# A change to a kernel

A Trainium2 kernel in raw Bass. Each change is traced through the code before it is run; then its result is given, and at the end why.

## The inputs

From the reference program:

~~~python
D_MODEL = 1024
BATCH = 1
SEQ = 1024
DEPTH = 2
DEC_BATCH = 8
DEC_SEQ = 1
PAST_LEN = 4096
PAGE_SIZE = 128
N_A_LAYERS = DEPTH // 2
N_B_LAYERS = DEPTH - N_A_LAYERS
HEAD_DIM = 64
A_GROUPS = ((128, 1), (512, 4), (2048, 16))
N_GROUPS = len(A_GROUPS)
A_HEADS = D_MODEL // (2 * HEAD_DIM)
B_HEADS = D_MODEL // HEAD_DIM
B_KV_HEADS = 2
B_WINDOW = 128
D_FF = 2816
CONV_W = 3
ROPE_THETA = 10000.0
EPS = 1e-6
BLOCK = 128
kernel_name = "yoco_dilated_swa_sink_convffn_step"
_drawn_inputs = setup_inputs
def setup_inputs(seed: int = 0) -> dict:
    key = jax.random.key(seed)
    ks = iter(jax.random.split(key, 40))
    def nrm(shape, scale):
        return scale * jax.random.normal(next(ks), shape, jnp.float32)
    def gain(shape):
        return 1.0 + 0.05 * jax.random.normal(next(ks), shape, jnp.float32)
    def a_cache(window):
        return nrm((N_A_LAYERS, DEC_BATCH, 2, min(window, PAST_LEN), A_HEADS, HEAD_DIM), 1.0)
    tap_bias = (jnp.arange(CONV_W) == CONV_W - 1).astype(jnp.float32)[None, :, None]
    return {
        "x_prompt": nrm((BATCH, SEQ, D_MODEL), 1.0),
        "x_sample": nrm((DEC_BATCH, DEC_SEQ, D_MODEL), 1.0),
        "cache_a_kv_w128": a_cache(A_GROUPS[0][0]),
        "cache_a_kv_w512": a_cache(A_GROUPS[1][0]),
        "cache_a_kv_w2048": a_cache(A_GROUPS[2][0]),
        "cache_b_kv": nrm((DEC_BATCH, 2, min(B_WINDOW, PAST_LEN), B_KV_HEADS, HEAD_DIM), 1.0),
        "state_ffn_conv": nrm((DEPTH, DEC_BATCH, CONV_W - 1, 2 * D_FF), 1.0),
        "attn_norm_g": gain((DEPTH, D_MODEL)),
        "ffn_norm_g": gain((DEPTH, D_MODEL)),
        "a_w_in": nrm((N_A_LAYERS, D_MODEL, 3 * N_GROUPS * A_HEADS * HEAD_DIM), D_MODEL ** -0.5),
        "a_q_norm_g": gain((N_A_LAYERS, N_GROUPS, HEAD_DIM)),
        "a_k_norm_g": gain((N_A_LAYERS, N_GROUPS, HEAD_DIM)),
        "a_w_out": nrm((N_A_LAYERS, A_HEADS * HEAD_DIM, D_MODEL), (A_HEADS * HEAD_DIM) ** -0.5),
        "b_kv_norm_g": gain((D_MODEL,)),
        "b_w_kv": nrm((D_MODEL, 2 * B_KV_HEADS * HEAD_DIM), D_MODEL ** -0.5),
        "b_k_norm_g": gain((HEAD_DIM,)),
        "b_w_q": nrm((N_B_LAYERS, D_MODEL, B_HEADS * HEAD_DIM), D_MODEL ** -0.5),
        "b_q_norm_g": gain((N_B_LAYERS, HEAD_DIM)),
        "b_sinks": nrm((N_B_LAYERS, B_HEADS), 1.0),
        "b_w_out": nrm((N_B_LAYERS, B_HEADS * HEAD_DIM, D_MODEL), (B_HEADS * HEAD_DIM) ** -0.5),
        "ffn_w_up": nrm((DEPTH, D_MODEL, 2 * D_FF), D_MODEL ** -0.5),
        "ffn_conv_w": nrm((DEPTH, CONV_W, 2 * D_FF), 0.3) + tap_bias,
        "ffn_conv_b": nrm((DEPTH, 2 * D_FF), 0.02),
        "ffn_w_down": nrm((DEPTH, D_FF, D_MODEL), D_FF ** -0.5),
    }
def setup_inputs(seed=0):
    import zlib
    import numpy as np
    out = dict(_drawn_inputs(seed))
    spreads = {}
    factors = {'a_q_norm_g': 7.068, 'b_q_norm_g': 8.0, 'b_sinks': 7.785}
    for name, (base, spread) in spreads.items():
        noise = np.random.default_rng([zlib.crc32(name.encode()), seed]).standard_normal(out[name].shape)
        drawn = base * np.exp(spread * noise) if base else spread * noise
        out[name] = __import__('jax').numpy.asarray(drawn.astype(out[name].dtype))
    for name, factor in factors.items():
        out[name] = (out[name] * factor).astype(out[name].dtype)
    return out
~~~

## The kernel

This version passes the check below. Parts that the changes do not touch are left out, as marked.

~~~python
from contextlib import ExitStack
import numpy as np
import concourse.bass as bass
from concourse import mybir
F32 = mybir.dt.float32
F32R = mybir.dt.float32r
BF16 = mybir.dt.bfloat16
ALU = mybir.AluOpType
ACT = mybir.ActivationFunctionType
AX_X = mybir.AxisListType.X
P = 128
D = 1024
KC = D // P
SEQ = 1024
NS = 8
T = SEQ + NS
NT = 3
TH = T // NT
# ... lines 19 to 25 left out
B_CHUNKS = 8
# ... lines 27 to 29 left out
RING = 3
BODY = 6
A_CHUNKS = 36
NTILE = SEQ // P
U_QKV = RING
U_AOUT = U_QKV + A_CHUNKS
U_FFN0 = U_AOUT + 4
FFN_TURNS = FC // 2
FFN_UNITS = 6 * FFN_TURNS
U_KV = U_FFN0 + FFN_UNITS
U_BQ = U_KV + 2
U_BOUT = U_BQ + B_CHUNKS
U_FFN1 = U_BOUT + 8
U_END = U_FFN1 + FFN_UNITS
C_ID, C_ONES, C_BLK, C_ROT, C_E64, C_E128 = 0, 128, 256, 384, 512, 520
C_MQ, C_MK = 528, 1040
C_COS, C_SIN = 1552, 1552 + T
C_END = C_SIN + T
CUR, PREV_A, BOTH, PREV_B = range(4)
def shape_constants():
# ... lines 50 to 61 left out
    for n, v in enumerate(valid):
        m = np.where(v, 0.0, MASKED)
        c[:, C_MQ + n * P:C_MQ + (n + 1) * P] = m
        c[:, C_MK + n * P:C_MK + (n + 1) * P] = m.T
# ... lines 66 to 68 left out
    c[:, C_COS:C_COS + T] = np.cos(ang.astype(np.float64))
    c[:, C_SIN:C_SIN + T] = np.sin(ang.astype(np.float64))
# ... lines 71 to 102 left out
def build(nc, a, outs):
    with ExitStack() as ctx:
        def sb(name, shape, dt=F32):
            return ctx.enter_context(nc.sbuf_tensor(name, shape, dt))
        def sem(name):
            return ctx.enter_context(nc.semaphore(name))
        hT = sb("hT", [P, KC, T])
        xh = sb("xh", [P, KC, T], F32R)
        xl = sb("xl", [P, KC, T], F32R)
        w_raw = sb("w_raw", [P, RING, 1024])
        w_hi = sb("w_hi", [P, RING, 1024], F32R)
        w_lo = sb("w_lo", [P, RING, 1024], F32R)
        f_hi = sb("f_hi", [P, 2, T], F32R)
        f_lo = sb("f_lo", [P, 2, T], F32R)
        cst = sb("cst", [P, 528])
        rope = sb("rope", [P, 2, T])
# ... lines 119 to 123 left out
        rinv = sb("rinv", [P, T])
        norm_g = sb("norm_g", [P, 5, KC])
# ... lines 126 to 130 left out
        sink8 = sb("sink8", [2, B_CHUNKS])
        sink = sb("sink", [2, B_CHUNKS])
# ... lines 133 to 139 left out
        ones = cst[:, C_ONES:C_ONES + P]
        blk = cst[:, C_BLK:C_BLK + P]
        rot = cst[:, C_ROT:C_ROT + P]
        def carve(*sizes):
            at, views = 0, []
            for s in sizes:
                views.append(arena[:, at:at + s])
                at += s
            assert at <= ARENA, at
            return views
        scratch = nc.dram_tensor("scratch", [46, P, T], F32).ap()
# ... lines 151 to 155 left out
        h_set = sem("h_set")
# ... lines 157 to 159 left out
        gains_set = sem("gains_set")
        tab_turned = sem("tab_turned")
        tab_set = sem("tab_set")
        w_landed = [sem(f"w_landed{i}") for i in range(RING)]
        hi_ready = sem("hi_ready")
        lo_ready = sem("lo_ready")
        w_used = sem("w_used")
# ... lines 167 to 172 stand in the diff
        third_full = sem("third_full")
        acc_evac = sem("acc_evac")
        ssq_ready = sem("ssq_ready")
        rot_ready = sem("rot_ready")
        ln_done = sem("ln_done")
        r_ready = sem("r_ready")
        rot_used = sem("rot_used")
# ... lines 180 to 183 left out
        h_added = sem("h_added")
# ... lines 185 to 243 left out
        def unit_at(u0, m=0, i=0):
            assert m % RING == 0
            if m:
                return u0 % RING, u0 + m * i, u0 // RING + (m // RING) * i
            return u0 % RING, u0, u0 // RING
        def load(sp, src, u0, m=0, i=0):
            slot, u, _ = unit_at(u0, m, i)
            sp.wait_ge(lo_ready, u - RING + 1)
            sp.dma_start(w_raw[:, slot, :].rearrange("p (k n) -> p k n", n=src.shape[-1]), src) \
                .then_inc(w_landed[slot], 16)
        def split_hi(act, u0, m=0, i=0):
            slot, u, use = unit_at(u0, m, i)
            act.wait_ge(w_landed[slot], 16 * use)
            act.wait_ge(w_used, u - RING + 1)
            act.copy(w_hi[:, slot, :], w_raw[:, slot, :]).then_inc(hi_ready, 1)
        def split_ahead(act, u0, m=0, i=0):
            if m or u0 + 2 < U_END:
                split_hi(act, u0 + 2, m, i)
        def split_lo(pool, u0, m=0, i=0):
            slot, u, _ = unit_at(u0, m, i)
            pool.wait_ge(hi_ready, u + 1)
            pool.tensor_tensor(w_lo[:, slot, :], w_raw[:, slot, :], w_hi[:, slot, :].bitcast(F32),
                               ALU.subtract).then_inc(lo_ready, 1)
        def units_pool(pool, u0, u1):
            loops = (u1 - u0) // RING
            with pool.Fori(0, loops) as i:
                for e in range(RING):
                    split_lo(pool, u0 + e, RING, i)
            for u in range(u0 + RING * loops, u1):
                split_lo(pool, u)
        def product(pe, out, whi, wlo, ahi, alo, first, last):
# ... lines 275 to 280 stand in the diff
            return acc[:, 3 * (n % 2):3 * (n % 2) + 3, 0:TH]
        def wcols(w, c, width=P):
            return w.rearrange("(k p) (c n) -> p k c n", p=P, n=width)[:, :, c, :]
        w_in = a["a_w_in"].rearrange("l k n -> (l k) n")
        w_aout = a["a_w_out"].rearrange("l k n -> (l k) n")
        w_q = a["b_w_q"].rearrange("l k n -> (l k) n")
        w_bout = a["b_w_out"].rearrange("l k n -> (l k) n")
        xs = carve(1024, 1024, 512, 512, 1024, 1024)
# ... lines 289 to 292 left out
        def rows_in_sp(sp):
            sp.dma_start(cst[:], a["consts"][:, 0:528]).then_inc(ident_in, 16)
            for n in range(NTILE + 1):
                if n >= 2:
                    sp.wait_ge(x_turned, n - 1)
                if n < NTILE:
# ... lines 299 to 301 left out
                if n == 1:
                    for u in range(U_QKV, U_QKV + 3):
                        load(sp, wcols(w_in, u - U_QKV), u)
        def tables_sp(sp):
            gains = [a["attn_norm_g"][0], a["ffn_norm_g"][0], a["b_kv_norm_g"], a["attn_norm_g"][1],
                     a["ffn_norm_g"][1]]
            for n, g in enumerate(gains):
                sp.dma_start(norm_rows[KC * n:KC * n + KC, :], g.rearrange("(k p) -> k p", p=P)).then_inc(tab_in, 16)
# ... lines 310 to 336 left out
        head_rows, norm_rows = arena[0:46, 7168:7296], arena[0:5 * KC, 7296:7424]
        sink_rows = arena[0:B_CHUNKS, 7424:7426]
        def rows_in_pe(pe):
            pe.wait_ge(ident_in, 16)
            for n in range(NTILE + 1):
                pe.wait_ge(x_in[n % 2], 16 * (n // 2 + 1))
                if n >= 3:
                    pe.wait_ge(h_set, 2 * (n - 3) + 2)
                rows = P if n < NTILE else NS
                for c in range(KC):
# ... lines 347 to 351 left out
            pe.transpose(aux[:, 1, 64:64 + 5 * KC], norm_rows, ident[0:5 * KC, 0:5 * KC])
            pe.transpose(aux[0:2, 1, 128:128 + B_CHUNKS], sink_rows, ident[0:B_CHUNKS, 0:B_CHUNKS]) \
# ... lines 354 to 370 left out
        def rows_in_dve(v):
            v.memset(head_rows, 1.0).then_inc(gain_rows_set, 1)
            for n in range(NTILE + 1):
                v.wait_ge(x_turned, n + 1)
                rows = P if n < NTILE else NS
                for b in range(2):
                    v.tensor_copy(hT[:, 4 * b:4 * b + 4, P * n:P * n + rows],
                                  acc[:, (2 * n + b) % 6, :].rearrange("p (c n) -> p c n", n=P)[:, :, 0:rows]) \
                        .then_inc(h_set, 1)
            v.wait_ge(gains_turned, 1)
            v.tensor_copy(head_g[:], aux[:, 1, 0:46]).then_inc(gains_set, 1)
            v.tensor_copy(norm_g[:].rearrange("p n k -> p (n k)"), aux[:, 1, 64:64 + 5 * KC]).then_inc(gains_set, 1)
            v.tensor_copy(sink[:], aux[0:2, 1, 128:128 + B_CHUNKS]).then_inc(gains_set, 1)
# ... lines 384 to 391 left out
        def consts_dve(v):
# ... lines 393 to 398 left out
            for h in range(2):
                v.tensor_scalar(sel[:, h, :], ones[0:2, :], cst[0:2, C_ID + h:C_ID + h + 1], None, ALU.mult) \
                    .then_inc(const_set, 1)
            v.wait_ge(gains_set, 3)
            v.tensor_scalar(sink8[:], sink[:], 1.0 / SCALE, None, ALU.mult).then_inc(const_set, 1)
            v.wait_ge(const_set, 7)
            for h in range(2):
                half = HD * (1 - h)
                v.tensor_copy(sel_den[:, h, half:half + HD], sel[:, h, half:half + HD].bitcast(F32)) \
                    .then_inc(const_set, 1)
# ... lines 409 to 443 stand in the diff
            for k in range(KC):
                if k >= 2:
                    lo(k - 2)
                    v.wait_ge(n_lo, 8 * n + k - 1)
                v.scalar_tensor_tensor(xf_n[k % 2], hT[:, k, :], norm_g[:, n, k:k + 1], rinv[:],
                                       ALU.mult, ALU.mult).then_inc(n_x, 1)
            lo(KC - 2)
            lo(KC - 1)
        CH = 2
        CH_B = CH + A_CHUNKS
        Q_B = 24
        qg, sq_p, rr, ob0, ob1, t1b, t2b, lnb = carve(T, T, T, T, T, 2 * TH, 2 * TH, 2 * TH)
        outb = [ob0, ob1]
        def third(x, t):
            return x[:, TH * t:TH * t + TH]
        def counts_pe(pe):
            pe.sem_inc(w_used, RING)
            pe.sem_inc(third_full, 2 * CH)
# ... lines 462 to 468 stand in the diff
                pe.wait_ge(acc_evac, 3 * c - 3)
# ... lines 470 to 477 stand in the diff
        def proj_aux(pe, c, q, t):
            pe.wait_ge(acc_evac, 3 * c + t + 1)
            pe.wait_ge(ln_done, 3 * q + t)
            pe.matmul(aux[:, 0, 0:TH], blk, third(sq_p, t), start=True, stop=True).then_inc(ssq_ready, 1)
            pe.wait_ge(rot_used, 3 * q + t)
            pe.matmul(aux[:, 1, 0:TH], rot, third(qg, t), start=True, stop=True).then_inc(rot_ready, 1)
        def proj_evac(act, c, k, u0, m, i, t, gain):
            _, u, _ = unit_at(u0, m, i)
            if t < NT - 1:
                act.wait_ge(third_full, 2 * c + t + 1)
            else:
                act.wait_ge(w_used, u + 1)
            act.wait_ge(chunk_out, 3 * c + t - 2)
            if gain is not None:
                act.activation(third(sq_p, t), acc_set(k)[:, t, :], ACT.Square)
                act.activation(third(qg, t), acc_set(k)[:, t, :], ACT.Copy, scale=gain).then_inc(acc_evac, 1)
            else:
                act.copy(third(qg, t), acc_set(k)[:, t, :]).then_inc(acc_evac, 1)
        def proj_stat(act, q, t):
            s = third(lnb, t % 2)
            act.wait_ge(ssq_ready, 3 * q + t + 1)
            act.wait_ge(r_ready, 3 * q + t)
            act.activation(s, aux[:, 0, 0:TH], ACT.Ln, bias=eps[:], scale=1.0 / HD).then_inc(ln_done, 1)
            act.wait_ge(ln_done, 3 * q + t + 1)
            act.activation(third(rr, t), s, ACT.Exp, scale=-0.5).then_inc(r_ready, 1)
        def proj_dve(v, c, k, q, t):
            v.wait_ge(acc_evac, 3 * c + t + 1)
            if t == 0:
                v.wait_ge(stored[k], 8 * (c - k) - 16)
            if q is None:
# ... lines 508 to 510 left out
            v.wait_ge(chunk_out, 3 * c + t)
            v.tensor_tensor(s1, third(qg, t), third(rope[:, 0, :], t), ALU.mult).then_inc(qk_step, 1)
            v.wait_ge(rot_ready, 3 * q + t + 1)
            v.tensor_tensor(s2, aux[:, 1, 0:TH], third(rope[:, 1, :], t), ALU.mult).then_inc(rot_used, 1)
            v.wait_ge(qk_step, 2 * (3 * q + t) + 1)
            v.wait_ge(rot_used, 3 * q + t + 1)
            v.tensor_tensor(s1, s1, s2, ALU.add).then_inc(qk_step, 1)
# ... lines 518 to 529 stand in the diff
                        step(lambda: main(e + 1, BODY, i, t), lambda: aux_of(e, BODY, i, t))
            for n in range(3 * BODY + 1, A_CHUNKS):
# ... lines 532 to 540 stand in the diff
                if t == 0:
# ... lines 542 to 548 stand in the diff
                    for t in range(NT):
                        proj_dve(v, CH + e + BODY * i, e % 2, e + BODY * i, t)
            with v.Fori(0, 12 // BODY) as i:
                for e in range(BODY):
                    for t in range(NT):
                        proj_dve(v, CH + 24 + e + BODY * i, e % 2, None, t)
        def store_chunk(sp, c, k, to):
            sp.wait_ge(chunk_out, 3 * c + 3)
            sp.dma_start(to, outb[k]).then_inc(stored[k], 16)
        def proj_a_sp(sp):
            with sp.Fori(0, A_CHUNKS // BODY - 1) as i:
                for e in range(BODY):
                    load(sp, wcols(w_in, e + 3 + BODY * i), U_QKV + 3 + e, BODY, i)
                    store_chunk(sp, CH + e + BODY * i, e % 2, scratch[e + BODY * i])
            for n in range(A_CHUNKS - BODY, A_CHUNKS):
                if n + 3 < A_CHUNKS:
                    load(sp, wcols(w_in, n + 3), U_QKV + n + 3)
                else:
                    load(sp, wcols(w_aout, n + 3 - A_CHUNKS, 2 * P), U_QKV + n + 3)
# ... lines 568 to 583 stand in the diff
            split_ahead(act, U_KV)
            for t in range(NT):
                proj_evac(act, CH_B, 0, U_KV, 0, 0, t, head_g[:, 36:37])
            split_ahead(act, U_KV + 1)
# ... lines 588 to 594 stand in the diff
                    if n:
                        proj_stat(act, Q_B + n, t)
                    proj_evac(act, CH_B + 2 + n, n % 2, U_BQ + n, 0, 0, t, head_g[:, 38 + n:39 + n])
            for t in range(NT):
                proj_stat(act, Q_B + B_CHUNKS, t)
        def proj_b_dve(v):
            for t in range(NT):
# ... lines 602 to 608 stand in the diff
        def proj_b_sp(sp):
            for n in range(2 + B_CHUNKS):
                if n + 3 < 2 + B_CHUNKS:
                    load(sp, wcols(w_q, n + 1), U_KV + n + 3)
                else:
                    load(sp, wcols(w_bout, n + 3 - 2 - B_CHUNKS), U_KV + n + 3)
                store_chunk(sp, CH_B + n, n % 2, scratch[A_CHUNKS + n])
        ADDED = {"a": 0, 0: KC, "b": KC + KC * FFN_TURNS, 1: 2 * KC + KC * FFN_TURNS}
        def out_main(pe, n, k, u0, half, kcs, last_of_unit):
            slot, u, _ = unit_at(u0)
            pe.wait_ge(lo_ready, u + 1)
            w1 = w_hi[:, slot, :].rearrange("p (k n) -> p k n", k=kcs)
            w2 = w_lo[:, slot, :].rearrange("p (k n) -> p k n", k=kcs)
            for t in range(NT):
                for j in range(kcs):
                    mm = product(pe, acc_set(k)[:, t, :], w1[:, j, P * half:P * half + P],
                                 w2[:, j, P * half:P * half + P], third(xh[:, j, :], t), third(xl[:, j, :], t),
                                 j == 0, j == kcs - 1)
            mm.then_inc(w_used if last_of_unit else res_full, 1)
        def add_to_h(v, n, k):
            v.tensor_tensor(thirds(hT[:, n, :]), thirds(hT[:, n, :]), acc_set(k), ALU.add).then_inc(h_added, 1)
        def aout_pe(pe):
            pe.wait_ge(ZA.fin, 1)
            for n in range(KC):
                if n >= 2:
                    pe.wait_ge(h_added, n - 1)
                out_main(pe, n, n % 2, U_AOUT + n // 2, n % 2, 4, n % 2 == 1)
# ... lines 636 to 641 stand in the diff
                    v.wait_ge(res_full, n // 2 + 1)
# ... lines 643 to 648 stand in the diff
                if n >= 2:
                    pe.wait_ge(h_added, ADDED["b"] + n - 1)
                out_main(pe, n, n % 2, U_BOUT + n, 0, KC, True)
# ... lines 652 to 661 stand in the diff
        u_ext, c_out = [ug, uv], [cg, cv]
        UPS = 4 * FFN_TURNS
        CONV_STEPS = 4
        TURN_STEPS = 4 * CONV_STEPS
        LAST = FFN_TURNS - 1
        class Turn:
            def __init__(self, l, i, last):
                self.l, self.i, self.last = l, i, last
                self.m = 0 if last else 6
                self.off = 6 * i if last else 0
                self.ii = 0 if last else i
                self.unit0 = [U_FFN0, U_FFN1][l]
                self.up = UPS * l + 4 * i
                self.added = ADDED[l] + KC * i
                self.res = 4 + 7 * FFN_TURNS * l + 7 * i
                self.f = 2 * FFN_TURNS * l + 2 * i
                self.steps = TURN_STEPS * FFN_TURNS * l + CONV_STEPS + TURN_STEPS * i
                self.d0 = 4 if last else 5
            def unit(self, o):
                return self.unit0 + self.off + o, self.m, self.ii
            def no(self, o):
                return unit_at(*self.unit(o))[1]
        def turns(eng, l, body, *extra):
# ... lines 685 to 699 stand in the diff
        def ffn_turn_pe(pe, z):
            pe.wait_ge(h_added, z.added - 1)
            up_pe(pe, z.unit(1), 1)
            pe.wait_ge(h_added, z.added)
            pe.wait_ge(up_evac, z.up + 1)
            up_pe(pe, z.unit(2), 0)
            pe.wait_ge(up_evac, z.up + 2)
            up_pe(pe, z.unit(3), 1)
            if not z.last:
                pe.wait_ge(up_evac, z.up + 3)
                up_pe(pe, z.unit(4), 0)
            k0 = 0 if z.last else 1
            slots = [unit_at(*z.unit(z.d0 + e))[0] for e in range(2)]
            pe.wait_ge(lo_ready, z.no(z.d0 + 1) + 1)
            pe.wait_ge(flo_ready, z.f + 2)
            for n in range(KC):
                if n == 0:
                    pe.wait_ge(up_evac, z.up + (3 if z.last else 4))
                elif n == 1:
                    pe.wait_ge(up_evac, z.up + (4 if z.last else 5))
                else:
                    pe.wait_ge(h_added, z.added + n - 1)
                for t in range(NT):
                    for e, s in enumerate(slots):
                        mm = product(pe, acc_set(k0 + n)[:, t, :], w_hi[:, s, P * n:P * n + P],
                                     w_lo[:, s, P * n:P * n + P], third(f_hi[:, e, :], t),
                                     third(f_lo[:, e, :], t), e == 0, e == 1)
                        if n == KC - 1 and t == NT - 1:
                            mm.then_inc(w_used, 1)
                if n < KC - 1:
# ... lines 730 to 736 stand in the diff
            for s in range(5):
                mm = pe.transpose(aux[0:4 * FC, s // 4, P * (s % 4):P * (s % 4) + P],
                                  u_tail[:, 2 * s:2 * s + 2, :].rearrange("p a c -> p (a c)"), ident)
            mm.then_inc(tail_turned, 1)
        def up_evac_act(act, z, o, which, k):
            split_ahead(act, *z.unit(o))
            act.wait_ge(w_used, z.no(o) + 1)
            act.wait_ge(conv_out, z.up + o - 1)
            act.copy(thirds(u_ext[which][:, 2:U1]), acc_set(k)).then_inc(up_evac, 1)
        def gate_act(act, z, e):
# ... lines 747 to 750 left out
            act.wait_ge(w_used, z.no(1))
            act.copy(f_hi[:, e, :], fbuf).then_inc(fhi_ready, 1)
        def ffn_turn_act(act, z):
            up_evac_act(act, z, 1, VAL, 1)
            gate_act(act, z, 0)
            up_evac_act(act, z, 2, GATE, 0)
            up_evac_act(act, z, 3, VAL, 1)
            gate_act(act, z, 1)
            if not z.last:
                up_evac_act(act, z, 4, GATE, 0)
# ... lines 761 to 767 stand in the diff
            act.wait_ge(w_used, u0 + 1)
# ... lines 769 to 774 stand in the diff
            w = [cw[:, l, t, bass.ds(ch, 1)] for t in range(4)]
            state = [st_T[:, l, :, bass.ds(ch + 2 * FC * t, 1)] for t in range(2)]
            cs = c[:, SEQ:T].unsqueeze(2)
            v.wait_ge(up_evac, n + 1)
            v.wait_ge(f_raw, products)
            v.tensor_scalar(c[:, 0:T], u[:, 2:U1], w[2], w[3], ALU.mult, ALU.add).then_inc(conv_step, 1)
            v.tensor_copy(u_tail[:, :, bass.ds(ch, 1)], u[:, SEQ:U1].unsqueeze(2))
            v.wait_ge(conv_step, s + 1)
            v.scalar_tensor_tensor(c[:, 0:SEQ], u[:, 1:SEQ + 1], w[1], c[:, 0:SEQ], ALU.mult, ALU.add) \
                .then_inc(conv_step, 1)
            v.scalar_tensor_tensor(cs, state[1], w[1], cs, ALU.mult, ALU.add).then_inc(conv_step, 1)
            v.wait_ge(conv_step, s + 2)
            v.scalar_tensor_tensor(c[:, 0:SEQ], u[:, 0:SEQ], w[0], c[:, 0:SEQ], ALU.mult, ALU.add) \
                .then_inc(conv_step, 1)
            v.wait_ge(conv_step, s + 3)
            v.scalar_tensor_tensor(cs, state[0], w[0], cs, ALU.mult, ALU.add).then_inc(conv_out, 1)
# ... lines 791 to 797 left out
        def ffn_turn_dve(v, z):
# ... lines 799 to 806 left out
            if not z.last:
                conv_dve(v, l, z.up + 4, GATE, g + 2, s, z.f + 2)
            k0 = 0 if z.last else 1
            for n in range(KC):
                if n < KC - 1:
                    v.wait_ge(res_full, z.res + n + 1)
# ... lines 813 to 820 stand in the diff
            conv_dve(v, l, UPS * l, GATE, 0, TURN_STEPS * FFN_TURNS * l, 2 * FFN_TURNS * l)
            turns(v, l, ffn_turn_dve)
            v.wait_ge(tail_turned, l + 1)
            v.wait_ge(tail_out, 16 * TAILS * l)
            v.tensor_copy(tail_sb[0:4 * FC, 0:512], aux[0:4 * FC, 0, :]).then_inc(tail_set, 1)
            v.tensor_copy(tail_sb[0:4 * FC, 512:640], aux[0:4 * FC, 1, 0:P]).then_inc(tail_set, 1)
# ... lines 827 to 830 left out
        CACHE_PIECES = (A_PAIRS, B_CHUNKS, 2 * FFN_TURNS + 1)
# ... lines 832 to 840 left out
        def ffn_turn_sp(sp, z):
            l, g = z.l, 2 * z.i
            load(sp, wcols(up_w[l], g + FC), *z.unit(1))
            load(sp, wcols(up_w[l], g + 1), *z.unit(2))
            load(sp, wcols(up_w[l], g + 1 + FC), *z.unit(3))
            copy_piece(sp, 2, FFN_TURNS * l + z.i)
            if not z.last:
                load(sp, wcols(up_w[l], g + 2), *z.unit(4))
            for e in range(2):
                load(sp, down_unit(l, g + e), *z.unit(z.d0 + e))
        def ffn_sp(sp, l):
            load(sp, wcols(up_w[l], 0), [U_FFN0, U_FFN1][l])
# ... lines 853 to 862 left out
        class Buffers:
            def __init__(self, M):
                if M.ng > 1:
                    vt, pt, self.mrow, bm, self.stg, self.o_raw = carve(
                        24 * 192, 3 * 512, SEQ, 2 * M.cols, 4 * 512, SEQ)
                    self.q = [[x[:, 4 + g, 0:SEQ].bitcast(F32) for x in (xh, xl)] for g in range(NG)]
                    self.k = [x.bitcast(F32) for x in (f_hi[:, 0, 0:SEQ], f_hi[:, 1, 0:SEQ], f_lo[:, 0, 0:SEQ])]
                    self.v = [x.bitcast(F32) for x in (xh[:, 7, 0:SEQ], xl[:, 7, 0:SEQ], f_lo[:, 1, 0:SEQ])]
                    self.padded = [self.q[g][h] for g in range(NG) for h in range(2)]
                else:
                    q0, q1, k0, k1, vt, pt, self.mrow, bm, self.o_raw, self.e_row = carve(
# ... lines 874 to 881 left out
            def queries(self, g, hh, slot):
                return self.q[g][hh] if self.ng > 1 else self.q[slot]
# ... lines 884 to 891 left out
        def moves_pe(pe, M, S, it, r):
            B, nb, NM = BUF[id(M)], len(M.batches), len(moves(M))
            pe.wait_ge(S.v_in, 16 * (3 if M.ng > 1 else 2) * (r + 1))
            for n, (what, g, t0, cnt) in enumerate(moves(M)):
# ... lines 896 to 906 left out
        def moves_dve(v_, M, S, it, r):
            B, nb, NM = BUF[id(M)], len(M.batches), len(moves(M))
            for n, (what, g, t0, cnt) in enumerate(moves(M)):
# ... lines 910 to 919 left out
        def attn_pe(pe, M, S, it, r, slot=0):
            B, nb, NM = BUF[id(M)], len(M.batches), len(moves(M))
            if M.ng == 1:
                pe.wait_ge(S.k_in, 32 * (r + 1))
                pe.wait_ge(S.q_in[slot], 8 * (it - slot) + 16)
            for hh in range(2):
                for b, (g, kind, blocks) in enumerate(M.batches):
# ... lines 927 to 936 left out
                    for e, (tq, tk, _) in enumerate(blocks):
                        mm = pe.matmul(acc[:, n % 6, P * e:P * e + P], tile_tokens(B.queries(g, hh, slot), g, tq),
# ... lines 939 to 941 left out
            for g in range(M.ng):
                for t in range(NTILE):
# ... lines 944 to 946 left out
            def scores(n):
# ... lines 948 to 959 left out
                for e, (tq, tk, _) in enumerate(blocks):
                    mm = pe.matmul(acc[:, n % 6, P * e:P * e + P], tile_tokens(B.keys(g, hh), g, tk),
                                   tile_tokens(B.queries(g, hh, slot), g, tq), start=False,
                                   stop=e == len(blocks) - 1)
                mm.then_inc(S.sc_full, 1)
            def values(n):
# ... lines 966 to 977 left out
                for e, (tq, tk, _) in enumerate(blocks):
# ... lines 979 to 994 left out
        def attn_act(act, M, S, it):
# ... lines 996 to 1017 left out
            act.copy(xh[:, it, 0:SEQ], B.o).then_inc(S.o_hi, 1)
        def attn_pool(pool, M, S, it):
            B = BUF[id(M)]
            for hh in range(2):
                rows, _ = head_rows_of(hh)
# ... lines 1023 to 1028 left out
            pool.tensor_tensor(xl[:, it, 0:SEQ], B.o, xh[:, it, 0:SEQ].bitcast(F32), ALU.subtract).then_inc(S.o_lo, 1)
        def clear_dve(v_, M, S):
            B = BUF[id(M)]
            for n, x in enumerate(B.padded):
# ... lines 1033 to 1035 left out
        def attn_dve(v_, M, S, it):
            B, nb, pv0 = BUF[id(M)], len(M.batches), PV0[id(M)]
            bm = B.bm
            for hh in range(2):
                for b, (g, kind, blocks) in enumerate(M.batches):
# ... lines 1041 to 1078 left out
        def attn_a_sp(sp, i):
# ... lines 1080 to 1091 left out
            for w in (1, 0):
                for s, (g, t0, cnt) in enumerate(EXPORTS):
# ... lines 1094 to 1096 left out
                    first = t0 - (SEQ - kept) // P
                    dst = outs_g[g][0, 0, w].rearrange("(t p) (j h) d -> p t j (h d)", p=P, j=A_PAIRS)
                    sp.dma_start(dst[:, first:first + cnt, i, :],
# ... lines 1100 to 1102 left out
        PAIRS_KV = B_CHUNKS // 2
# ... lines 1104 to 1118 left out
        s_ring, s_kt, s_kvn, s_stc, s_all, s_pT, s_cols, s_qb, s_prod, s_dg, s_D, s_red, s_of = carve(
# ... lines 1120 to 1124 left out
        def sample_a_sp(sp):
# ... lines 1126 to 1129 left out
            sp.dma_start(s_cols, scratch[0:A_CHUNKS, :, SEQ:T].rearrange("c p t -> p c t")).then_inc(ZA.cols, 16)
            for n in range(2 * STEPS_A):
# ... lines 1132 to 1138 left out
                if n == 4:
                    sp.wait_ge(ZA.kt, 6)
                    for w2 in range(2):
                        for g2 in range(NG):
                            W = GROUPS[g2][0]
                            sp.dma_start(out_caches[g2][0, :, w2, W - 1].rearrange("s h d -> s (h d)"),
                                         s_kvn[0:NS, CROW * (3 * w2 + g2):CROW * (3 * w2 + g2) + CROW]) \
                                .then_inc(ZA.out, 16)
        def sample_a_pe(pe):
# ... lines 1148 to 1156 left out
            for g in range(NG):
                for h in range(2):
                    mm = pe.matmul(aux[32 * h:32 * h + 32, 1, g:g + 1],
                                   s_prod[HD * h:HD * h + HD, 32 * g:32 * g + 32], ones[HD * h:HD * h + HD, 0:1],
# ... lines 1161 to 1215 left out
        def sample_a_dve(v):
# ... lines 1217 to 1261 left out
            v.tensor_tensor(xl[:, 0:4, SEQ:T], s_of.rearrange("p (c s) -> p c s", s=NS),
                            xh[:, 0:4, SEQ:T].bitcast(F32), ALU.subtract).then_inc(ZA.fin, 1)
        def sample_a_act(act):
# ... lines 1265 to 1268 left out
            act.copy(xh[:, 0:4, SEQ:T], s_of.rearrange("p (c s) -> p c s", s=NS)).then_inc(ZA.act, 1)
        NH = 2 * B_CHUNKS
        b_k, b_v, b_kt, b_cols, b_qb, b_prod, b_stc, b_all, b_pT, b_dg, b_D, b_kvn, b_red, b_of, b_new, b_rows = carve(
# ... lines 1272 to 1275 left out
        def sample_b_sp(sp):
            nb = len(MB.batches)
            sp.wait_ge(SB.pv, PV0[id(MB)] + 2 * nb * B_CHUNKS)
            sp.wait_ge(SB.o_lo, B_CHUNKS)
            sp.dma_start(b_cols, scratch[A_CHUNKS:46, :, SEQ:T].rearrange("c p t -> p c t")).then_inc(ZB.cols, 16)
# ... lines 1281 to 1283 left out
            for w, x in enumerate((b_k, b_v)):
# ... lines 1285 to 1292 left out
        def sample_b_pe(pe):
            nb = len(MB.batches)
            pe.wait_ge(SB.sc_exp, 2 * nb * B_CHUNKS)
            pe.wait_ge(SB.o_out, 2 * B_CHUNKS)
# ... lines 1297 to 1308 left out
            pe.matmul(aux[:, 1, 0:1], b_prod, ones[:, 0:1], start=True, stop=True)
# ... lines 1310 to 1326 left out
        def sample_b_dve(v):
# ... lines 1328 to 1373 left out
            v.tensor_tensor(xl[:, :, SEQ:T], b_of, xh[:, :, SEQ:T].bitcast(F32), ALU.subtract).then_inc(ZB.fin, 1)
        def sample_b_act(act):
# ... lines 1376 to 1379 left out
            act.copy(xh[:, :, SEQ:T], b_of).then_inc(ZB.act, 1)
        yp = outs["y_prompt"].rearrange("b s d -> (b s) d")
        ys = outs["y_sample"].rearrange("b s d -> (b s) d")
        def rows_out_pe(pe):
            pe.wait_ge(h_added, ADDED[1] + KC * FFN_TURNS)
            for n in range(NTILE + 1):
                rows = P if n < NTILE else NS
                if n >= 3:
                    pe.wait_ge(y_set, 2 * (n - 3) + 2)
                for c in range(KC):
                    mm = pe.transpose(acc[0:rows, (2 * n + c // 4) % 6, P * (c % 4):P * (c % 4) + P],
                                      hT[:, c, P * n:P * n + rows], ident)
                mm.then_inc(y_turned, 1)
        def rows_out_dve(v):
            for n in range(NTILE + 1):
                rows = P if n < NTILE else NS
# ... lines 1396 to 1401 left out
        def rows_out_sp(sp):
            for n in range(NTILE + 1):
                sp.wait_ge(y_set, 2 * n + 2)
                if n < NTILE:
# ... lines 1406 to 1417 left out
        def _(sp):
# ... lines 1419 to 1428 left out
            for n in range(3):
                load(sp, wcols([a["b_w_kv"], a["b_w_kv"], w_q][n], [0, 1, 0][n]), U_KV + n)
# ... lines 1431 to 1437 left out
            for n in range(3, KC):
# ... lines 1439 to 1451 left out
        def _(pool):
            pool.sem_inc(lo_ready, RING)
            units_pool(pool, U_QKV, U_AOUT + 2)
# ... lines 1455 to 1457 left out
            with pool.Fori(0, B_CHUNKS) as i:
                attn_pool(pool, MB, SB, i)
            units_pool(pool, U_BOUT + 2, U_END)
        @block.scalar
        def _(act):
            act.preload_act_table_set("natural_log_exp_and_others")
            counts_act(act)
            split_hi(act, U_QKV)
# ... lines 1466 to 1480 stand in the diff
            sample_b_act(act)
            bout_act(act)
            ffn_act(act, 1)
        @block.vector
        def _(v):
# ... lines 1486 to 1492 stand in the diff
            clear_dve(v, MA, SA)
            with v.Fori(0, A_PAIRS) as i:
                moves_dve(v, MA, SA, i, i)
                attn_dve(v, MA, SA, i)
# ... lines 1497 to 1503 stand in the diff
            clear_dve(v, MB, SB)
            for kv in range(2):
                moves_dve(v, MB, SB, PAIRS_KV * kv, kv)
                with v.Fori(0, PAIRS_KV) as i:
                    attn_dve(v, MB, SB, PAIRS_KV * kv + i)
            sample_b_dve(v)
# ... lines 1510 to 1513 left out
        def _(pe):
# ... lines 1515 to 1519 left out
            pe.wait_ge(chunk_out, 3 * CH_B)
# ... lines 1521 to 1528 left out
            pe.wait_ge(chunk_out, 3 * (CH_B + 2 + B_CHUNKS))
            pe.wait_ge(SB.cleared, 1)
            pe.sem_inc(SB.pv, PV0[id(MB)])
            for kv in range(2):
                moves_pe(pe, MB, SB, PAIRS_KV * kv, kv)
                with pe.Fori(0, PAIRS_KV // 2) as i:
                    for e in range(2):
                        attn_pe(pe, MB, SB, PAIRS_KV * kv + 2 * i + e, kv, slot=e)
# ... lines 1537 to 1552 left out
def kernel(**inputs):
# ... lines 1554 to 1566 left out
    return tuple(r.results[0]["out_" + name] for name, _ in OUTPUTS)
~~~

## The check

Each version is built for the chip and then run in the instruction-level simulator with its race detector on. The run must end, and the outputs must be finite and agree with the reference within bounds. A version can fail by a data race, a semaphore race, a deadlock, NaN or inf, wrong values, a read of memory that it has not written, or a refusal by the build. The simulator fills memory that was never written with NaN and refuses most reads of bytes that still belong to an earlier tile.

## Change 1, to the kernel above

~~~diff
--- before.py
+++ after.py
@@ -167,6 +167,7 @@
         n_sq = sem("n_sq")
         n_mm = sem("n_mm")
         n_stat = sem("n_stat")
+        n_add = sem("n_add")
         n_x = sem("n_x")
         n_hi = sem("n_hi")
         n_lo = sem("n_lo")
@@ -275,6 +276,16 @@
             pe.matmul(out, whi, ahi, start=first, stop=False)
             pe.matmul(out, whi, alo, start=False, stop=False)
             return pe.matmul(out, wlo, ahi, start=False, stop=last)
+        def normed_product(pe, slot, n):
+            w1 = w_hi[:, slot, :].rearrange("p (k n) -> p k n", n=P)
+            w2 = w_lo[:, slot, :].rearrange("p (k n) -> p k n", n=P)
+            for j in range(KC):
+                pe.wait_ge(n_lo, 8 * n + j + 1)
+                for t in range(NT):
+                    mm = product(pe, acc_set(0)[:, t, :], w1[:, j, :], w2[:, j, :],
+                                 xh[:, j, TH * t:TH * t + TH], xl[:, j, TH * t:TH * t + TH], j == 0, j == KC - 1)
+                    if j == KC - 1:
+                        yield mm
         def thirds(x):
             return x.rearrange("p (t n) -> p t n", n=TH)
         def acc_set(n):
@@ -409,35 +420,37 @@
             v.wait_ge(const_set, 9)
             v.tensor_scalar(sink_col[:], sink_col[:], 1.0 / SCALE, None, ALU.mult).then_inc(const_set, 1)
         CONSTS_SET = 10
-        n_bufs = carve(5 * T, T, T, T, T)[1:]
-        sq_n, xf_n = n_bufs[0:2], n_bufs[2:4]
-        SQ0 = {0: 0, 1: 8, 2: 16, 4: 24}
-        ST0 = {0: 0, 1: 2, 2: 4, 4: 6}
-        def norm_act(act, n, before, stat=True):
-            before(act)
-            if stat:
-                for k in range(KC):
-                    if k >= 2:
-                        act.wait_ge(n_mm, SQ0[n] + k - 1)
-                    act.activation(sq_n[k % 2], hT[:, k, :], ACT.Square).then_inc(n_sq, 1)
-                act.wait_ge(n_mm, SQ0[n] + KC)
+        xf_n = carve(T, T)
+        sq_n0, sq_n1, sq_sum = carve(7000, T, T, T)[1:]
+        sq_n = [sq_n0, sq_n1]
+        STAT = {0: 0, 1: 1, 2: 2, 4: 3}
+        def square_act(act, n, k, ready):
+            ready(act)
+            if k > 1:
+                act.wait_ge(n_add, 7 * STAT[n] + k - 2)
+            act.activation(sq_sum if k == 0 else sq_n[k % 2], hT[:, k, :], ACT.Square).then_inc(n_sq, 1)
+        def square_dve(v, n, k):
+            v.wait_ge(n_sq, 8 * STAT[n] + k + 1)
+            if k:
+                v.wait_ge(n_add, 7 * STAT[n] + k - 1)
+                v.tensor_tensor(sq_sum, sq_sum, sq_n[k % 2], ALU.add).then_inc(n_add, 1)
+        def norm_act(act, n):
+            if n in STAT:
+                act.wait_ge(n_mm, STAT[n] + 1)
                 act.activation(thirds(rinv[:]), acc_set(0), ACT.Ln, bias=eps[:], scale=1.0 / D).then_inc(n_stat, 1)
-                act.wait_ge(n_stat, ST0[n] + 1)
+                act.wait_ge(n_stat, 2 * STAT[n] + 1)
                 act.activation(rinv[:], rinv[:], ACT.Exp, scale=-0.5).then_inc(n_stat, 1)
             for k in range(KC):
                 act.wait_ge(n_x, 8 * n + k + 1)
                 act.copy(xh[:, k, :], xf_n[k % 2]).then_inc(n_hi, 1)
         def norm_pe(pe, n):
-            for k in range(KC):
-                pe.wait_ge(n_sq, SQ0[n] + k + 1)
-                for t in range(NT):
-                    mm = pe.matmul(acc_set(0)[:, t, :], ones, sq_n[k % 2][:, TH * t:TH * t + TH],
-                                   start=(k == 0), stop=(k == KC - 1))
-                mm.then_inc(n_mm, 1)
-        def norm_dve(v, n, before, stat=True):
-            before(v)
-            if stat:
-                v.wait_ge(n_stat, ST0[n] + 2)
+            pe.wait_ge(n_add, 7 * STAT[n] + 7)
+            for t in range(NT):
+                mm = pe.matmul(acc_set(0)[:, t, :], ones, sq_sum[:, TH * t:TH * t + TH], start=True, stop=True)
+            mm.then_inc(n_mm, 1)
+        def norm_dve(v, n):
+            if n in STAT:
+                v.wait_ge(n_stat, 2 * STAT[n] + 2)
             def lo(k):
                 v.wait_ge(n_hi, 8 * n + k + 1)
                 v.tensor_tensor(xl[:, k, :], xf_n[k % 2], xh[:, k, :].bitcast(F32), ALU.subtract).then_inc(n_lo, 1)
@@ -462,7 +475,12 @@
         def counts_act(act):
             act.sem_inc(hi_ready, RING)
             act.sem_inc(acc_evac, 3 * CH)
-        def proj_main(pe, c, k, u0, m, i, t, norm=None):
+        def proj_normed(pe, c, u0, n):
+            pe.wait_ge(lo_ready, u0 + 1)
+            pe.wait_ge(acc_evac, 3 * c - 3)
+            for t, mm in enumerate(normed_product(pe, u0 % RING, n)):
+                mm.then_inc(w_used if t == NT - 1 else third_full, 1)
+        def proj_main(pe, c, k, u0, m, i, t):
             slot, u, _ = unit_at(u0, m, i)
             if t == 0:
                 pe.wait_ge(lo_ready, u + 1)
@@ -470,8 +488,6 @@
             w1 = w_hi[:, slot, :].rearrange("p (k n) -> p k n", n=P)
             w2 = w_lo[:, slot, :].rearrange("p (k n) -> p k n", n=P)
             for j in range(KC):
-                if norm is not None and t == 0:
-                    pe.wait_ge(n_lo, 8 * norm + j + 1)
                 mm = product(pe, acc_set(k)[:, t, :], w1[:, j, :], w2[:, j, :], third(xh[:, j, :], t),
                              third(xl[:, j, :], t), j == 0, j == KC - 1)
             mm.then_inc(w_used if t == NT - 1 else third_full, 1)
@@ -518,12 +534,11 @@
             v.wait_ge(qk_step, 2 * (3 * q + t) + 2)
             v.wait_ge(r_ready, 3 * q + t + 1)
             v.tensor_tensor(third(outb[k], t), s1, third(rr, t), ALU.mult).then_inc(chunk_out, 1)
-        def proj_a(eng, main, aux_of, aux_first):
+        def proj_a(eng, first, main, aux_of, aux_first):
             def step(one, other):
                 for f in (other, one) if aux_first else (one, other):
                     f()
-            for t in range(NT):
-                main(0, 0, 0, t)
+            first()
             with eng.Fori(0, 3) as i:
                 for e in range(BODY):
                     for t in range(NT):
@@ -532,9 +547,8 @@
                 for t in range(NT):
                     step(lambda: main(n, 0, 0, t), lambda: aux_of(n - 1, 0, 0, t) if n <= 24 else None)
         def proj_a_pe(pe):
-            proj_a(pe,
-                   lambda n, m, i, t: proj_main(pe, CH + n + m * i, n % 2, U_QKV + n, m, i, t,
-                                                norm=0 if n == 0 else None),
+            proj_a(pe, lambda: proj_normed(pe, CH, U_QKV, 0),
+                   lambda n, m, i, t: proj_main(pe, CH + n + m * i, n % 2, U_QKV + n, m, i, t),
                    lambda n, m, i, t: proj_aux(pe, CH + n + m * i, n + m * i, t), False)
         def proj_a_act(act):
             def main(n, m, i, t):
@@ -542,7 +556,7 @@
                     split_ahead(act, U_QKV + n, m, i)
                 gain = None if m == 0 and n >= 24 else head_g[:, bass.ds(n + m * i, 1)] if m else head_g[:, n:n + 1]
                 proj_evac(act, CH + n + m * i, n % 2, U_QKV + n, m, i, t, gain)
-            proj_a(act, main, lambda n, m, i, t: proj_stat(act, n + m * i, t), True)
+            proj_a(act, lambda: [main(0, 0, 0, t) for t in range(NT)], main, lambda n, m, i, t: proj_stat(act, n + m * i, t), True)
         def proj_a_dve(v):
             with v.Fori(0, 24 // BODY) as i:
                 for e in range(BODY):
@@ -568,16 +582,15 @@
                 store_chunk(sp, CH + n, n % 2, scratch[n])
         def proj_b_pe(pe):
             norm_pe(pe, 2)
-            for t in range(NT):
-                proj_main(pe, CH_B, 0, U_KV, 0, 0, t, norm=2)
+            proj_normed(pe, CH_B, U_KV, 2)
             for t in range(NT):
                 proj_main(pe, CH_B + 1, 1, U_KV + 1, 0, 0, t)
                 proj_aux(pe, CH_B, Q_B, t)
-            for n in range(B_CHUNKS):
+            proj_normed(pe, CH_B + 2, U_BQ, 3)
+            for n in range(1, B_CHUNKS):
                 for t in range(NT):
-                    proj_main(pe, CH_B + 2 + n, n % 2, U_BQ + n, 0, 0, t, norm=3 if n == 0 else None)
-                    if n:
-                        proj_aux(pe, CH_B + 1 + n, Q_B + n, t)
+                    proj_main(pe, CH_B + 2 + n, n % 2, U_BQ + n, 0, 0, t)
+                    proj_aux(pe, CH_B + 1 + n, Q_B + n, t)
             for t in range(NT):
                 proj_aux(pe, CH_B + 1 + B_CHUNKS, Q_B + B_CHUNKS, t)
         def proj_b_act(act):
@@ -588,7 +601,8 @@
             for t in range(NT):
                 proj_stat(act, Q_B, t)
                 proj_evac(act, CH_B + 1, 1, U_KV + 1, 0, 0, t, None)
-            norm_act(act, 3, lambda e: e.wait_ge(w_used, U_BQ), stat=False)
+            act.wait_ge(w_used, U_BQ)
+            norm_act(act, 3)
             for n in range(B_CHUNKS):
                 split_ahead(act, U_BQ + n)
                 for t in range(NT):
@@ -602,7 +616,7 @@
                 proj_dve(v, CH_B, 0, Q_B, t)
             for t in range(NT):
                 proj_dve(v, CH_B + 1, 1, None, t)
-            norm_dve(v, 3, lambda e: e.wait_ge(w_used, U_BQ), stat=False)
+            norm_dve(v, 3)
             for n in range(B_CHUNKS):
                 for t in range(NT):
                     proj_dve(v, CH_B + 2 + n, n % 2, Q_B + 1 + n, t)
@@ -636,6 +650,11 @@
         def aout_act(act):
             for n in range(4):
                 split_ahead(act, U_AOUT + n)
+                for k in (2 * n - 2, 2 * n - 1):
+                    if k >= 0:
+                        square_act(act, 1, k, lambda e: e.wait_ge(h_added, k + 1))
+            for k in (KC - 2, KC - 1):
+                square_act(act, 1, k, lambda e: e.wait_ge(h_added, k + 1))
         def aout_dve(v):
             for n in range(KC):
                 if n % 2 == 0:
@@ -643,6 +662,9 @@
                 else:
                     v.wait_ge(w_used, U_AOUT + n // 2 + 1)
                 add_to_h(v, n, n % 2)
+                if n:
+                    square_dve(v, 1, n - 1)
+            square_dve(v, 1, KC - 1)
         def bout_pe(pe):
             pe.wait_ge(ZB.fin, 1)
             for n in range(KC):
@@ -652,10 +674,16 @@
         def bout_act(act):
             for n in range(KC):
                 split_ahead(act, U_BOUT + n)
+                if n:
+                    square_act(act, 4, n - 1, lambda e: e.wait_ge(h_added, ADDED["b"] + n))
+            square_act(act, 4, KC - 1, lambda e: e.wait_ge(h_added, ADDED["b"] + KC))
         def bout_dve(v):
             for n in range(KC):
                 v.wait_ge(w_used, U_BOUT + n + 1)
                 add_to_h(v, n, n % 2)
+                if n:
+                    square_dve(v, 4, n - 1)
+            square_dve(v, 4, KC - 1)
         U1 = T + 2
         ug, uv, cg, cv, ebuf, fbuf, tail_sb = carve(U1, U1, T, T, T, T, 640)
         GATE, VAL = 0, 1
@@ -685,15 +713,13 @@
             with eng.Fori(0, LAST) as i:
                 body(eng, Turn(l, i, False))
             body(eng, Turn(l, LAST, True))
-        def up_pe(pe, unit, k, norm=None):
+        def up_pe(pe, unit, k):
             slot, u, _ = unit_at(*unit)
             pe.wait_ge(lo_ready, u + 1)
             w1 = w_hi[:, slot, :].rearrange("p (k n) -> p k n", n=P)
             w2 = w_lo[:, slot, :].rearrange("p (k n) -> p k n", n=P)
             for t in range(NT):
                 for j in range(KC):
-                    if norm is not None and t == 0:
-                        pe.wait_ge(n_lo, 8 * norm + j + 1)
                     mm = product(pe, acc_set(k)[:, t, :], w1[:, j, :], w2[:, j, :], third(xh[:, j, :], t),
                                  third(xl[:, j, :], t), j == 0, j == KC - 1)
             mm.then_inc(w_used, 1)
@@ -730,7 +756,10 @@
                     mm.then_inc(res_full, 1)
         def ffn_pe(pe, l):
             norm_pe(pe, 1 + 3 * l)
-            up_pe(pe, ([U_FFN0, U_FFN1][l], 0, 0), 0, norm=1 + 3 * l)
+            u0 = [U_FFN0, U_FFN1][l]
+            pe.wait_ge(lo_ready, u0 + 1)
+            *_, mm = normed_product(pe, u0 % RING, 1 + 3 * l)
+            mm.then_inc(w_used, 1)
             turns(pe, l, ffn_turn_pe)
             pe.wait_ge(conv_out, UPS * (l + 1))
             pe.wait_ge(tail_set, 2 * l)
@@ -761,7 +790,7 @@
             split_ahead(act, *z.unit(z.d0))
             split_ahead(act, *z.unit(z.d0 + 1))
         def ffn_act(act, l):
-            norm_act(act, 1 + 3 * l, lambda e: e.wait_ge(h_added, ADDED[l]))
+            norm_act(act, 1 + 3 * l)
             act.preload_act_table_set("silu_and_others")
             u0 = [U_FFN0, U_FFN1][l]
             split_ahead(act, u0)
@@ -769,6 +798,8 @@
             act.copy(thirds(u_ext[GATE][:, 2:U1]), acc_set(0)).then_inc(up_evac, 1)
             turns(act, l, ffn_turn_act)
             if l == 0:
+                for k in range(KC):
+                    square_act(act, 2, k, lambda e: e.wait_ge(h_added, ADDED["b"] - KC + k + 1))
                 act.preload_act_table_set("natural_log_exp_and_others")
         def conv_dve(v, l, n, which, ch, s, products):
             u, c = u_ext[which], c_out[which]
@@ -813,8 +844,13 @@
                 else:
                     v.wait_ge(w_used, z.no(z.d0 + 1) + 1)
                 add_to_h(v, n, k0 + n)
+                if z.last and l == 0 and n:
+                    square_dve(v, 2, n - 1)
+            if z.last and l == 0:
+                square_dve(v, 2, KC - 1)
         def ffn_dve(v, l):
-            norm_dve(v, 1 + 3 * l, lambda e: e.wait_ge(h_added, ADDED[l]))
+            norm_dve(v, 1 + 3 * l)
+            v.wait_ge(n_lo, 8 * (1 + 3 * l) + KC)
             for n in range(2):
                 v.memset(u_ext[n][:, 0:2], 0.0).then_inc(chain, 1)
             v.wait_ge(chain, 2 * (l + 1))
@@ -1466,15 +1502,17 @@
             split_hi(act, U_QKV + 1)
             act.wait_ge(const_set, CONSTS_SET)
             act.wait_ge(tab_set, 6)
-            norm_act(act, 0, lambda e: e.wait_ge(h_set, 2 * (NTILE + 1)))
+            for k in range(KC):
+                square_act(act, 0, k, lambda e: e.wait_ge(h_set, 2 * (NTILE + 1)))
+            norm_act(act, 0)
             proj_a_act(act)
             with act.Fori(0, A_PAIRS) as i:
                 attn_act(act, MA, SA, i)
             sample_a_act(act)
             aout_act(act)
             ffn_act(act, 0)
+            norm_act(act, 2)
             act.wait_ge(tail_out, 16 * TAILS)
-            norm_act(act, 2, lambda e: e.wait_ge(h_added, ADDED["b"]))
             proj_b_act(act)
             with act.Fori(0, B_CHUNKS) as i:
                 attn_act(act, MB, SB, i)
@@ -1486,7 +1524,9 @@
             v.sem_inc(chunk_out, 3 * CH)
             rows_in_dve(v)
             consts_dve(v)
-            norm_dve(v, 0, lambda e: None)
+            for k in range(KC):
+                square_dve(v, 0, k)
+            norm_dve(v, 0)
             proj_a_dve(v)
             for k in range(2):
                 v.wait_ge(stored[k], 16 * A_CHUNKS // 2)
@@ -1497,7 +1537,7 @@
             sample_a_dve(v)
             aout_dve(v)
             ffn_dve(v, 0)
-            norm_dve(v, 2, lambda e: e.wait_ge(h_added, ADDED["b"]))
+            norm_dve(v, 2)
             proj_b_dve(v)
             for k in range(2):
                 v.wait_ge(stored[k], 16 * 46 // 2)
~~~

### Trace

1. Hunks in order:
- Adds semaphore `n_add` and `normed_product`: j outer, t inner, on `acc_set(0)`.
- Moves `xf_n` to `carve(T, T)`. Squares go to `carve(7000, T, T, T)[1:]`.
- Adds `square_act` and `square_dve`. `norm_pe` makes one ones-product per third from `sq_sum`. The `before` arguments go.
- Adds `proj_normed` and its callers in proj A and proj B; the FFN calls `normed_product` itself.
- `aout`, `bout` and the last turn of layer 0 carry the squares.
- `ffn_dve` gains a wait on `n_lo`. The `tail_out` wait moves behind `norm_act(act, 2)`.

2. Addresses. T = 1032, TH = 344. `xf_n[0]` is arena 0..1032 and `xf_n[1]` is 1032..2064. `sq_n0` is 7000..8032, `sq_n1` 8032..9064, `sq_sum` 9064..10096. The old norm buffers ran 5160..9288. The bound `ARENA` is not printed, so no total can be formed. New neighbours: `qg` 0..1032, `sq_p` 1032..2064, `ug` 0..1034, `uv` 1034..2068, `tail_sb` 6196..6836, `lnb` 6536..7224.

3. Square counts, STAT = S. ACT k=2 writes `sq_n0` after `n_add` 7S; its last reader was add 6 of the earlier norm. k=3 writes `sq_n1` after 7S+1, which is add 1 done. k=7 waits 7S+5, add 5 done. DVE at k=1 waits `n_sq` 8S+2 and `n_add` 7S; at k=7 it waits 7S+6 before reading `sq_sum` again. PE waits 7S+7. Does the next k=0 overwrite `sq_sum` under PE? ACT passed `n_mm` S+1 in the earlier `norm_act`, which closes it.

4. Norm 0 and the staged gains. `sq_n0` covers `head_rows` and `norm_rows` at 7168..7424. ACT waits `const_set` 10; the DVE path to it contains `v.wait_ge(gains_set, 3)`, which follows `gains_turned`. The transposes have therefore read those rows. The input rows under `xf_n` are read before `h_set`, and `h_set` precedes the first square.

5. `normed_product`. Each third has its own bank, so three open groups do not clear one another's bits; the Trainium skill's PSUM page makes the cleared region the 2 KiB bank. `start` is at j=0 per bank and `stop` at j=7. The generator yields three matmuls: two `third_full` and one `w_used`, as `proj_evac` expects. In the FFN, `*_, mm` takes the last for `w_used`.

6. Is `acc_set(0)` free? For norm 1, `n_add` 14 comes after square 7, which waited `h_added` 8, so both sets have been added. Ln reads it before `n_x`, and `normed_product` waits `n_lo`. For `proj_normed(pe, CH_B + 2, U_BQ, 3)`, the wait `acc_evac` 3c-3 means chunk CH_B has left set 0.

7. Deadlock in `aout`? ACT n=1 splits unit U_AOUT+3 once unit U_AOUT is used, then squares 0 and 1 after `h_added` 1 and 2. DVE adds 0 and 1, then asks square 0. ACT n=2 needs unit U_AOUT+1 used, so PE n=3, which needs `h_added` 2; DVE adds 2 and asks square 1, already issued. ACT n=3 needs PE n=5, which needs `h_added` 4. That is produced before DVE asks for square 4. `bout` advances one unit per square. In the last FFN turn the targets run KC*FFN_TURNS+1 to `ADDED["b"]`, which that turn's eight adds give.

8. `xf_n` against `ug`/`uv`. ACT writes `ug` after `w_used`, which PE gives only after all eight `n_lo`. DVE's memset of the first columns follows `v.wait_ge(n_lo, 8 * (1 + 3 * l) + KC)`. That wait covers DVE's own last reads of `xf_n`; ACT's reads were already covered by `n_hi`. Norm 2's write of `xf_n` follows `n_stat`, hence all adds and convolutions.

9. Moved `tail_out`: norm 2 touches 0..2064 and 7000..10096, clear of `tail_sb`. `t2b` and `lnb` are written only after ACT's evacuations, behind the wait. It closes.

10. Norm 0 and norm 2 against `qg`/`sq_p`: the first evacuation needs `third_full`, after n_lo for j=7. PE therefore holds ACT back until every `xf_n` read is finished.

11. Norm 3 removes DVE's `w_used` wait. `xl` writes still sit behind `n_hi`, and ACT issues that only after `act.wait_ge(w_used, U_BQ)`. So `xh` and `xl` are safe from PE's KV products.

12. Norm 3's first `xf_n` writes. DVE runs `proj_dve(v, CH_B + 1, 1, None, t)` for t = 0..2, then `norm_dve(v, 3)`. Since 3 is not in `STAT`, `n_stat` is skipped. At k=0 nothing is waited on, because `lo` and the `n_lo` wait begin at k=2. The `scalar_tensor_tensor` writes arena 0..1032, all of `qg`. For the V chunk `proj_evac` puts data in `qg`, and its reuse rule is `chunk_out`, so the `q is None` branch is the reader; its body is left out. The t=2 read covers 688..1032.

13. Can another route order them? `acc_evac` orders ACT's write before that read. `rot_ready` and `r_ready` of CH_B finish PE's reads of `qg` and `sq_p`. Neither speaks of the V reads by DVE. Only `chunk_out` 3*(CH_B+2) would, and no printed line waits for it on DVE before the first `xf_n` write. The k=1 write to `sq_p` has no V reader.

14. Does DVE order suffice? The Vector page says an op not held starts before its predecessor has finished, and that the drain is not a visibility fence; it measures read-after-write, not this write-after-read. The kernel itself waits for its own DVE reads: `n_lo` 8n+k-1 after `lo(k - 2)`, `chunk_out` 3c+t before `s1`, and the memset wait of step 8. By that discipline the norm 3 overwrite is unordered. The old place, 7224 upward, did not overlap `qg`.

15. Sample buffers under 0..2064 and 7000..10096: the carve sizes and output waits are left out, so nothing is concluded there.

16. Weighing: counts, banks and progress hold. The one open pair is DVE's read of V in `qg` and DVE's next write of `xf_n[0]`, present on every run at norm 3. Values would probably survive, so the forecast is a data race report, with doubt over whether same-engine order satisfies the detector.

Verdict before the run: it fails with a data race (chance of passing: 36 in 100).

### Result

The version deadlocked.

~~~text
DeadlockException: Deadlock detected!
simulate(): machine quiescent with 44 timeline(s) still parked — deadlock:
  core 0 I-2057: parked on SemWait { wait: SyncWait { sync_type: semaphore, id: 118, ant_name: Some("w_used"), wait_mode: sem_ge_imm, wait_value: Some(108), wait_reg: None }, receive_overhead_ns: 8 }
  core 0 I-4046: parked on SemWait { wait: SyncWait { sync_type: semaphore, id: 119, ant_name: Some("n_sq"), wait_mode: sem_ge_imm, wait_value: Some(17), wait_reg: None }, receive_overhead_ns: 11 }
  core 0 I-556: parked on SemWait { wait: SyncWait { sync_type: semaphore, id: 148, ant_name: Some("tail_set"), wait_mode: sem_ge_imm, wait_value: Some(2), wait_reg: None }, receive_overhead_ns: 0 }
  core 0 I-945: parked on SemWait { wait: SyncWait { sync_type: semaphore, id: 116, ant_name: Some("hi_ready"), wait_mode: sem_ge_reg, wait_value: None, wait_reg: Some("Pool_tmp_942") }, receive_overhead_ns: 35 }
  core 0 I-9490: parked on SemWait { wait: SyncWait { sync_type: semaphore, id: 138, ant_name: Some("h_added"), wait_mode: sem_ge_imm, wait_value: Some(91), wait_reg: None }, receive_overhead_ns: 29 }
[cut]
~~~

## Trying a fix

The message, cut after five lines, shows `w_used` 108, `n_sq` 17 and `h_added` 91. Step 7 missed this cycle because it left out ACT's splits. In layer 0's last turn `z.d0` is 4, so the down units are 107 and 108. ACT's `split_ahead(act, *z.unit(z.d0 + 1))` prepares unit 110 and waits for `w_used` 108. PE gives that only at n=7, but at n=4 it waits for `h_added` 91. DVE has added n=0 and n=1, reaching 90, and its `square_dve(v, 2, n - 1)` waits for `n_sq` 17. ACT would issue that square only after `turns`. A repair must put the squares ahead of this split; postponing DVE's adds would lose the overlap. `aout` and `bout` have no such cycle. Steps 12 to 14 leave norm 3's overwrite of `qg` unordered; a `chunk_out` wait closes it.

~~~diff
--- before.py
+++ after.py
@@ -617,4 +617,5 @@
             for t in range(NT):
                 proj_dve(v, CH_B + 1, 1, None, t)
+            v.wait_ge(chunk_out, 3 * (CH_B + 2))
             norm_dve(v, 3)
             for n in range(B_CHUNKS):
@@ -789,4 +790,7 @@
                 up_evac_act(act, z, 4, GATE, 0)
             split_ahead(act, *z.unit(z.d0))
+            if z.last and z.l == 0:
+                for k in range(KC):
+                    square_act(act, 2, k, lambda e: e.wait_ge(h_added, z.added + k + 1))
             split_ahead(act, *z.unit(z.d0 + 1))
         def ffn_act(act, l):
@@ -799,6 +803,4 @@
             turns(act, l, ffn_turn_act)
             if l == 0:
-                for k in range(KC):
-                    square_act(act, 2, k, lambda e: e.wait_ge(h_added, ADDED["b"] - KC + k + 1))
                 act.preload_act_table_set("natural_log_exp_and_others")
         def conv_dve(v, l, n, which, ch, s, products):
~~~

Unit 108 is split by `up_evac_act(act, z, 3, VAL, 1)`, so PE can run all eight outputs while ACT squares. Targets 89 to 96 match the adds, and the split for unit 110 then finds `w_used` at 109. The added `chunk_out` count is reached by DVE's own six copies and products of the two KV chunks. The remaining risk is a race, hidden by the deadlock, where the moved buffers meet sample buffers in left-out lines. Chance of passing: 77 in 100.

The patched version passed the check.

The pass confirms that squares ahead of the last split break the cycle; the patched version was not run on a chip. It cures the fault and keeps the carried squares, but unit 110's split now waits behind all eight. Moving ScalarE's squares, in the second and third hunks, is not the "must" that the text before the patch claims: VectorE's calls of `square_dve` could also follow all eight adds, with the squares left after `turns`. No run tested the `chunk_out` wait alone; "copies" guesses at the left-out V branch.

## Why change 1 failed

The rule comes from the code: a wait holds back everything later in its engine's stream, so work that another engine needs must not stand behind a wait which can be satisfied only after that engine has got past its own wait for the work.

Before the change VectorE's adds waited only for TensorE's products, and ScalarE squared after the last turn, so its late split held nobody up. A chip would hang too; the Trainium skill on debugging hangs names unsatisfiable semaphore waits as a cause.

The trace in hindsight. Step 7 failed. For the last FFN turn it only checked that the targets end at `ADDED["b"]`: "which that turn's eight adds give". It assumed that ScalarE reaches the squares while those adds proceed, without listing what ScalarE must pass first. Unlike `aout` and `bout`, this stage releases its units only at its end: `if n == KC - 1 and t == NT - 1:` shows it. Step 16's "counts, banks and progress hold" is therefore false.

The race of steps 12 to 14 was neither confirmed nor refuted. The failing version deadlocked before norm 3, and the patched version, which keeps the overlap of `xf_n[0]` with `qg`, passed with the `chunk_out` wait in place. No run shows whether that wait is needed.

To carry over. When a change makes one engine's accumulate loop wait for work from another engine, list every wait that stands before that work in the other engine's stream, and check that none needs progress that becomes possible only after the loop's own wait is met.
